# A change to a kernel

A Trainium2 kernel in raw Bass. Each change is traced through the code before it is run; then its result is given, and at the end why.

## The inputs

From the reference program:

~~~python
D_MODEL = 1024
BATCH = 1
SEQ = 512
DEPTH = 1
HEAD_DIM = 64
NORM_EPS = 1e-6
RWKV_HEADS = 8
RWKV_WIDTH = RWKV_HEADS * HEAD_DIM
LORA_DECAY = 64
LORA_AAA = 64
LORA_GATE = 128
RWKV_COLS = 3 * RWKV_WIDTH + LORA_DECAY + LORA_AAA + LORA_GATE
RWKV_SPLITS = (RWKV_WIDTH, 2 * RWKV_WIDTH, 3 * RWKV_WIDTH,
               3 * RWKV_WIDTH + LORA_DECAY, 3 * RWKV_WIDTH + LORA_DECAY + LORA_AAA)
RWKV_GN_EPS = 64e-5
CONV_WIDTH = 512
CONV_K = 3
CONV_COLS = 3 * CONV_WIDTH
ATTN_GROUPS = ((128, 1), (512, 4), (2048, 16))
HEADS_PER_GROUP = 4
ATTN_HEADS = HEADS_PER_GROUP * len(ATTN_GROUPS)
ATTN_WIDTH = ATTN_HEADS * HEAD_DIM
ATTN_COLS = 3 * ATTN_WIDTH
ATTN_OUT_WIDTH = HEADS_PER_GROUP * HEAD_DIM
ALIBI_MAX_EXP = 8.0
N_BRANCH = 3
GATE_COLS = N_BRANCH * D_MODEL
IN_COLS = RWKV_COLS + CONV_COLS + ATTN_COLS + GATE_COLS
IN_SPLITS = (RWKV_COLS, RWKV_COLS + CONV_COLS, RWKV_COLS + CONV_COLS + ATTN_COLS)
D_FF = ((8 * D_MODEL + 767) // 768) * 256
~~~

The reference program's inputs, by name, type and shape:

~~~text
x: float32 [1, 512, 1024]
norm_mix_pre: float32 [1, 1024]
norm_mix_post: float32 [1, 1024]
norm_ffn_pre: float32 [1, 1024]
norm_ffn_post: float32 [1, 1024]
w_in: float32 [1, 1024, 8704]
rwkv_mu: float32 [1, 1792]
rwkv_w0: float32 [1, 512]
rwkv_w_up: float32 [1, 64, 512]
rwkv_a0: float32 [1, 512]
rwkv_a_up: float32 [1, 64, 512]
rwkv_g_up: float32 [1, 128, 512]
rwkv_k_k: float32 [1, 512]
rwkv_k_a: float32 [1, 512]
rwkv_r_k: float32 [1, 8, 64]
rwkv_ln_w: float32 [1, 512]
rwkv_ln_b: float32 [1, 512]
conv_w: float32 [1, 3, 512]
w_branch: float32 [1, 1280, 1024]
w_out: float32 [1, 1024, 1024]
w_ffn_in: float32 [1, 1024, 5632]
w_ffn_out: float32 [1, 2816, 1024]
~~~

## The kernel

This version passes the check below. Parts that the changes do not touch are left out, as marked.

~~~python
import math
from contextlib import ExitStack
import concourse.bass as bass
from concourse import mybir
def hybrid_layer(nc, x, norm_mix_post, norm_ffn_pre, norm_ffn_post, w_in, rwkv_w_up, rwkv_a_up, rwkv_g_up,
                 rwkv_ln_w, rwkv_ln_b, w_branch, w_out, w_ffn_in, w_ffn_out, x_t, channel_params, out, spill):
    F = mybir.dt.float32
    R = mybir.dt.float32r
    I32 = mybir.dt.int32
    ALU = mybir.AluOpType
    ACT = mybir.ActivationFunctionType
    AX = mybir.AxisListType.X
    P = 128
    SEQ, D = x.shape[1], x.shape[2]
    NT = SEQ // P
    KT = D // P
    HD = 64
    RW = rwkv_ln_w.shape[1]
    NH = RW // HD
    NJ = RW // P
    CW = 512
    CJ = CW // P
    HG, NG, NK = 4, 3, 2
# ... lines 24 to 29 left out
    RT = 3 * NJ + 2
    GATE0 = w_in.shape[2] - 3 * D
    PROJ_T = GATE0 // P
    CONV_T = 0
    ATT_T = RT + 3 * CJ
    SPILL_CONV, SPILL_ATT, SPILL_GATE = 0, 3 * CJ, PROJ_T - RT
# ... lines 36 to 40 left out
    PITCH = SEQ + PAD
    LEVELS = 6
    SC = 256
    SLOT = KT * SC
    N_RWKV = RT * P // SC
# ... lines 46 to 54 left out
    S_FIN = S_OUT + N_OUT
# ... lines 56 to 60 left out
    C_W0 = C_MU + RT
    C_A0 = C_W0 + NJ
    C_KK = C_A0 + NJ
    C_KA = C_KK + NJ
# ... lines 65 to 75 left out
    with ExitStack() as ctx:
        top = [(nc.sbuf_base + 127) // 128 * 128]
        def size(shape):
            return (4 * math.prod(shape[1:]) + 31) // 32 * 32
        def fixed(name, shape, dt=F):
            t = nc.alloc_sbuf_tensor_at(name, shape, dt, offset=top[0])
            top[0] += size(shape)
            return t
        w_raw = fixed("w_raw", [P, 2, SLOT])
        w_hi = fixed("w_hi", [P, 2, SLOT], R)
        w_lo = fixed("w_lo", [P, 2, SLOT], R)
        AT_A = top[0]
        a_hi = fixed("a_hi", [P, KT, SEQ], R)
        a_lo = fixed("a_lo", [P, KT, SEQ], R)
        ident = fixed("ident", [P, P])
        causal_chunk = fixed("causal_chunk", [P, 4, HD])
        AT_RUN = top[0]
        chunk_run = fixed("chunk_run", [P, SEQ])
        head_rows = nc.alloc_sbuf_tensor_at("head_rows", [P, 2 * P], F, offset=top[0])
        level_mask = fixed("level_mask", [P, LEVELS, HD // 2])
        ident_pair = fixed("ident_pair", [P, HD])
# ... lines 97 to 102 stand in the diff
        small = fixed("small", [P, 128])
        RESIDUE = (nc.sbuf_base + 127) // 128 * 128 % 512
        ARENA = top[0] + (RESIDUE - top[0]) % 512
        def arena(name, shape, offset, dt=F):
            assert ARENA + offset + size(shape) <= nc.sbuf_usable_end, (name, offset)
            return nc.alloc_sbuf_tensor_at(name, shape, dt, offset=ARENA + offset), offset + size(shape)
# ... lines 109 to 111 left out
        AT_S = up32(RT * PITCH * 4)
        AT_C = up32((RT + CJ) * PITCH * 4)
        AT_Q = up32(ATT_T * PITCH * 4)
        y_c, AT_TAIL = arena("y_c", [P, 2, SEQ], AT_YC)
        causal, _ = arena("causal", [P, 2, P], AT_Q)
        wide_mask, _ = arena("wide_mask", [P, LEVELS, HD], AT_Q + 4 * 2 * P)
# ... lines 118 to 122 left out
        b_hi, o = arena("b_hi", [P, KT, SEQ], (AT_Q + 4 * 5 * P + 511) // 512 * 512, R)
        b_lo, o = arena("b_lo", [P, KT, SEQ], o, R)
# ... lines 125 to 127 left out
        bias_win, _ = arena("bias_win", [P, HG, 2 * P], AT_YC)
        bias_dil, AT_ROWS = arena("bias_dil", [P, HG, 2 * P], AT_TAIL)
# ... lines 130 to 137 left out
        skip_f, _ = arena("skip_f", [P, P], AT_ROWS + 4 * 2 * NJ * P)
        weights, _ = arena("weights", [P, NK, SEQ], AT_TAIL)
# ... lines 140 to 144 left out
        yb_hi, o = arena("yb_hi", [P, CJ, SEQ], (up32((CONV_T + CJ) * PITCH4) + 511) // 512 * 512, R)
        yb_lo, _ = arena("yb_lo", [P, CJ, PITCH], CONV_T * PITCH4, R)
        pt_buf, o = arena("pt_buf", [P, 2, 2 * SEQ], o)
        ya_hi_last, o = arena("ya_hi_last", [P, 1, SEQ], o, R)
# ... lines 149 to 151 left out
        ya_hi_pair = nc.alloc_sbuf_tensor_at("ya_hi_pair", [P, 2, SEQ], R, offset=AT_LORA)
        ya_hi_next = nc.alloc_sbuf_tensor_at("ya_hi_next", [P, 1, SEQ], R, offset=AT_RUN)
# ... lines 154 to 158 left out
        xm, o = arena("xm", [P, RT, P], AT_Q)
        sig, e = arena("sig", [P, 2, NJ, P], o)
        wt, _ = arena("wt", [P, NH, HD], o)
        cum, o = arena("cum", [P, NJ, P], e)
        tt, _ = arena("tt", [P, NH, HD], e)
        prev, o = arena("prev", [P, NJ, P], o)
        ep, o = arena("ep", [P, NJ, P], o)
        kk, e = arena("kk", [P, NJ, P], o)
# ... lines 167 to 183 stand in the diff
        yc_lo, o = arena("yc_lo", [P, 2, SEQ], o, R)
        assert o <= ATT_T * PITCH4
        g_att, o = arena("g_att", [P, KT, SEQ], up32((ATT_T + 2) * PITCH4))
        tmp, o = arena("tmp", [P, 2, SEQ], o)
        merged, o = arena("merged", [P, KT, SEQ], o)
        g_ab, o = arena("g_ab", [P, 2, 2, 2, SEQ], max(o, AT_TAIL))
        assert o <= (AT_TAIL + 4 * (5 * NH * HD + NJ * P + 2 * RW) + 512 + 511) // 512 * 512
# ... lines 191 to 196 left out
        BLK, HALF = KT // 2 * P, SEQ // 2
# ... lines 198 to 200 left out
        for i in range(N_FORMS):
            t, o = arena(f"form_hi_{i}", [P, KT // 2, HALF], o, R)
            form_hi.append(t)
            t, o = arena(f"form_lo_{i}", [P, KT // 2, HALF], o, R)
            form_lo.append(t)
        AT_FORM = lambda i: 4 * FT * SEQ + i * 4 * KT * HALF
        x1, _ = arena("x1", [P, NT, D], o)
        squares, row_at = arena("squares", [P, D], AT_FORM(S3))
        row, _ = arena("row", [P, D], row_at)
        gain_ffn, _ = arena("gain_ffn", [P, D], AT_FORM(A22))
        f_hi, f_lo = [], []
        for i in range(2):
            t, o = arena(f"f_hi_{i}", [P, 2, SEQ], AT_FORM(i), R)
            f_hi.append(t)
            t, o = arena(f"f_lo_{i}", [P, 2, SEQ], o, R)
            f_lo.append(t)
        a_norm, _ = arena("a_norm", [P, KT, SEQ], 4 * SEQ * 6)
        s_raw, _ = arena("s_raw", [P, 4, KT // 2, HALF], 4 * SEQ * 14)
        f_gate = nc.alloc_sbuf_tensor_at("f_gate", [P, SEQ], F, offset=AT_RUN)
        f_silu = nc.alloc_sbuf_tensor_at("f_silu", [P, SEQ], F, offset=AT_RUN + 4 * SEQ)
        def turned_over(name, shape, offset, dt=F):
            assert offset + size(shape) <= 2 * 4 * KT * SEQ
            return nc.alloc_sbuf_tensor_at(name, shape, dt, offset=AT_A + offset), offset + size(shape)
        late_hi, o = turned_over("late_hi", [P, 2, 3 * BLK], 0, R)
        late_lo, o = turned_over("late_lo", [P, 2, 3 * BLK], o, R)
# ... lines 226 to 230 left out
        first_late_hi, _ = arena("first_late_hi", [P, 3 * BLK], 4 * SEQ * 8, R)
        first_late_lo, _ = arena("first_late_lo", [P, 3 * BLK], 4 * SEQ * 11, R)
        t12_raw = nc.alloc_sbuf_tensor_at("t12_raw", [P, 2 * BLK], F, offset=AT_RUN)
        t4_first, _ = arena("t4_first", [P, 2, BLK], 4 * SEQ * 18)
        t12_first, _ = arena("t12_first", [P, 2 * BLK], 4 * SEQ * 14)
        t12_second, _ = arena("t12_second", [P, 2 * BLK], 4 * SEQ * 16)
        x1_wide, o = arena("x1_wide", [P, NT, D], 0)
        z_gained, o = arena("z_gained", [P, 2, D], o)
        ps = ctx.enter_context(nc.psum_tensor("ps", [P, 8, SEQ], F))
        class Signal:
            def __init__(self, name, per=1):
                self.sem, self.per = ctx.enter_context(nc.semaphore(name)), per
            def at(self, turn=0, k=0):
                return turn * self.per + k + 1
        def sem(name):
            return ctx.enter_context(nc.semaphore(name))
        raw_loaded = [sem("raw_loaded_even"), sem("raw_loaded_odd")]
        hi_ready, lo_ready, slot_used = sem("hi_ready"), sem("lo_ready"), sem("slot_used")
# ... lines 249 to 255 stand in the diff
        root_x_ready, rstd_x_ready, a_ready = sem("root_x_ready"), sem("rstd_x_ready"), sem("a_ready")
        ln_loaded, spilled = sem("ln_loaded"), [sem("spilled_even"), sem("spilled_odd")]
        win_loaded, dil_loaded, conv_loaded = sem("win_loaded"), sem("dil_loaded"), sem("conv_loaded")
        conv_step, scores_read = sem("conv_step"), sem("scores_read")
# ... lines 260 to 272 left out
        a_hi_ready, a_lo_ready = sem("a_hi_ready"), sem("a_lo_ready")
        proj_out = sem("proj_out")
        v_turned, v_ready = sem("v_turned"), sem("v_ready")
        scores_done, scores_max, probs_ready = sem("scores_done"), sem("scores_max"), sem("probs_ready")
        probs_turned, probs_t_ready, pv_done = sem("probs_turned"), sem("probs_t_ready"), sem("pv_done")
# ... lines 278 to 287 stand in the diff
        mt_done, mt_ready = Signal("mt_done", NH // 2), Signal("mt_ready", NH // 2)
        pairs_ready, halves_ready = Signal("pairs_ready"), Signal("halves_ready")
        excess_done, excess_turned = Signal("excess_done", LEVELS - 1), Signal("excess_turned", LEVELS - 2)
        cross_done, cross_ready = Signal("cross_done"), Signal("cross_ready")
        w_done, w_ready = Signal("w_done"), Signal("w_ready")
        x_done, x_ready = Signal("x_done", 2), Signal("x_ready", 2)
        u_done, u_ready = Signal("u_done", 2), Signal("u_ready", 2)
        s_done, s_ready = Signal("s_done", 2), Signal("s_ready", 2)
        y_done = Signal("y_done", 2)
        y_mid, y_sq, y_var = Signal("y_mid"), Signal("y_sq"), Signal("y_var")
        y_std, y_ready, y_turned, y_a_ready = Signal("y_std"), Signal("y_ready"), Signal("y_turned"), Signal("y_a_ready")
# ... lines 299 to 309 left out
                self.sem, self.base = earlier, used
        def after_turns(signal):
            return Later(signal.sem, NT * signal.per)
        mix_loaded = [Later(second_loaded[i], 16) for i in range(2, 4)]
        plain_lo_landed = [[sem(f"plain_lo_landed_{b}_{half}") for half in range(2)] for b in range(2)]
# ... lines 315 to 329 stand in the diff
        late_hi_made = after_turns(ops_ready)
        late_neg_made = after_turns(g_ready)
        late_lo_first = after_turns(rk_ready)
        plain_neg = after_turns(y_a_ready)
        p1_done = after_turns(toks_done)
        q5_done = after_turns(toks_ready)
        c11_done = after_turns(bonus_done)
        u2_done = after_turns(pairs_ready)
        c12_done = after_turns(halves_ready)
        u3_done = after_turns(cross_done)
        c21_done = after_turns(cross_ready)
        p1_kept = after_turns(w_done)
        q5_kept = after_turns(w_ready)
        y_less = after_turns(y_mid)
        gate1_made = after_turns(y_std)
        f1_made = after_turns(y_turned)
        gate2_made = after_turns(u_done)
# ... lines 347 to 371 left out
        at = lambda h, c: c if h < NH // 2 else 1 - c
# ... lines 373 to 407 left out
        row_scale = g_up
# ... lines 409 to 428 left out
        row_diag = lora_up[:].rearrange("p (t c) -> p t c", t=NT)
# ... lines 430 to 435 left out
        class Chain:
            def __init__(self, eng, s):
                self.eng, self.sem, self.base, self.k, self.per, self.turn = eng, s, 0, 0, 0, 0
            def link(self, ins):
                self.k += 1
                ins.then_inc(self.sem, 1)
                self.eng.wait_ge(self.sem, self.turn * self.per + self.base + self.k)
            def loop(self, per):
                self.base, self.k, self.per = self.base + self.k, 0, per
            def begin(self, turn):
                self.turn, self.k = turn, 0
            def end(self, turns):
                assert self.k == self.per, (self.k, self.per)
                self.base, self.k, self.per, self.turn = self.base + self.per * turns, 0, 0, 0
        @block.sync
        def _(sp):
# ... lines 452 to 456 left out
            def load(n, parts):
                b = par(n)
# ... lines 459 to 462 left out
            def par(n):
                return par.b
            half8 = lambda b: w_raw[:, b].rearrange("p (k c) -> p k c", k=KT)
            half2 = lambda b: w_raw[:, b].rearrange("p (k c) -> p k c", k=2)
            xt = x_t.rearrange("(k p) t -> p k t", p=P)
            for i, (k0, k1) in enumerate(PIECES):
                sp.dma_start(x_ct[:, k0:k1], xt[:, k0:k1]).then_inc(piece_loaded[i], 16)
# ... lines 470 to 478 stand in the diff
            FIRST_LATE = S_REST - 3
            with sp.Fori(1, FIRST_LATE // 2, 1) as i:
                for b in range(2):
                    par.b = b
                    load(i * 2 + b, [(half8(b), wi2[i, b])])
            sd = spill.rearrange("t p s -> p t s")
            sp.wait_ge(xm_ready.sem, NT)
# ... lines 486 to 488 left out
            for n in range(FIRST_LATE, S_REST + 2):
                par.b = n % 2
                load(n, [(half8(par.b), wi[n])])
# ... lines 492 to 496 left out
            for n in range(S_REST + 2, N_WIN):
                par.b = n % 2
                load(n, [(half8(par.b), wi[n])])
# ... lines 500 to 502 left out
            def load_merge(g):
                par.b = S_MERGE[g] % 2
                load(S_MERGE[g], [(half8(par.b), wb[:, 0:2 * NJ, g * SC:(g + 1) * SC])])
# ... lines 506 to 510 left out
            par.b = S_ATT % 2
            load(S_ATT, [(half2(par.b), wb[:, 2 * NJ:BT, :])])
# ... lines 513 to 527 left out
            for m in range(N_OUT):
                par.b = (S_OUT + m) % 2
                load(S_OUT + m, [(half2(par.b), wo[m])])
# ... lines 531 to 539 left out
            for n in range(N_PLAIN):
                par.b = (S_FIN + n) % 2
                dst = w_raw[:, par.b].rearrange("p (k half c) -> p k half c", k=KT, half=2)
                if n == N_PLAIN - 1:
                    lo_summed(sp, n - 2)
                    for half in range(2):
                        sp.dma_start(dst[:, :, half], wf2[n, half]).then_inc(raw_loaded[par.b], 16)
                else:
                    load(S_FIN + n, [(dst[:, :, 0], wf2[n, 0]), (dst[:, :, 1], wf2[n, 1])])
            def mix_raw_free(s):
                sp.wait_ge(b_lo_made.sem, b_lo_made.base + s + 1)
                sp.wait_ge(t4_made.sem, t4_made.base + s + 1)
# ... lines 552 to 563 left out
            for m in range(N_FOUT):
                par.b = (S_FOUT + m) % 2
                if m < 2:
                    mix_raw_free(N_MIX - 2 + m)
                    sp.dma_start(half2(par.b), wd[m]).then_inc(raw_loaded[par.b], 16)
                else:
                    load(S_FOUT + m, [(half2(par.b), wd[m])])
# ... lines 571 to 589 left out
        def _(pool):
# ... lines 591 to 593 left out
            def low(n, b):
                pool.wait_ge(hi_ready, n + 1)
                for q in range(LO_PARTS):
                    c = slice(q * SLOT // LO_PARTS, (q + 1) * SLOT // LO_PARTS)
                    g.tensor_tensor(w_lo[:, b, c], w_raw[:, b, c], w_hi[:, b, c].bitcast(F), ALU.subtract).then_inc(lo_ready, 1)
            for i, (k0, k1) in enumerate(PIECES):
# ... lines 600 to 604 left out
                g.tensor_tensor(w_lo[:, 0, c], w_raw[:, 0, c], w_hi[:, 0, c].bitcast(F),
                                ALU.subtract).then_inc(piece_lo_ready if k1 < KT else lo_ready, 1 if k1 < KT else LO_PARTS)
# ... lines 607 to 674 left out
            def b_low(s):
                b = mix_buf(s)
                pool.wait_ge(b_hi_made.sem, b_hi_made.base + s + 1)
                g.tensor_tensor(w_lo[:, b, 0:2 * BLK], w_raw[:, b, 0:2 * BLK], w_hi[:, b, 0:2 * BLK].bitcast(F),
                                ALU.subtract).then_inc(b_lo_made.sem, 1)
            def t12_low(s):
                b = mix_buf(s)
                pool.wait_ge(t12_hi_made.sem, t12_hi_made.base + s + 1)
                g.tensor_tensor(w_lo[:, b, 2 * BLK:], t12_of(s)[:], w_hi[:, b, 2 * BLK:].bitcast(F),
                                ALU.subtract).then_inc(t12_lo_made.sem, 1)
# ... lines 685 to 711 left out
        def _(act):
# ... lines 713 to 715 left out
            def high(n, loaded, b):
# ... lines 717 to 719 left out
                s.copy(w_hi[:, b], w_raw[:, b]).then_inc(hi_ready, 1)
            def root_mean_square(src, junk, c, root, squared, n, done):
                s.activation(junk, src, ACT.Square, accum_out=stat[:, c:c + 1]).then_inc(squared, 1)
# ... lines 723 to 725 left out
            def z_root_of(t, turn, slots):
                if t < NT - 1:
                    act.wait_ge(z_tile_done, turn * (NT - 1) + t + 1)
                else:
                    act.wait_ge(slot_used, slots)
                root_mean_square(z_of(t), squares[:], S_Z + t, (S_SIGMA, S_Z)[turn] + t, z_squared, turn * NT + t + 1, z_root)
# ... lines 732 to 734 left out
            def high_turned(t):
                for half in range(2):
                    act.wait_ge(turned, 2 * t + half + 1)
                    s.copy(a_hi[:, 4 * half:4 * half + 4, t * P:(t + 1) * P], turned_half(t, half)).then_inc(h_hi_ready, 1)
            k0, k1 = PIECES[0]
            act.dma_start(params[:, 0:N_PARAMS], channel_params).then_inc(params_loaded, 16)
# ... lines 741 to 744 left out
            act.wait_ge(params_loaded, 16)
            for i, (k0, k1) in enumerate(PIECES):
                act.wait_ge(piece_loaded[i], 32)
                c = slice(k0 * SC, k1 * SC)
                s.copy(w_hi[:, 0, c], w_raw[:, 0, c]).then_inc(piece_hi_ready if k1 < KT else hi_ready, 1)
# ... lines 750 to 755 left out
                s.copy(w_hi[:, 1, c], w_raw[:, 1, c]).then_inc(second_hi_ready if k1 < KT else hi_ready, 1)
            for k in range(KT):
                if k >= 3:
                    act.wait_ge(sq_added, k - 2)
                s.activation(sq_x[:, k % 2] if k else sq_sum[:], x_ct[:, k], ACT.Square).then_inc(sq_made, 1)
# ... lines 761 to 765 left out
            for i in range(NT):
# ... lines 767 to 769 left out
                s.copy(a_hi[:, 2 * i:2 * i + 2], x_ct[:, 2 * i:2 * i + 2]).then_inc(a_hi_ready, 1)
# ... lines 771 to 773 left out
            def rwkv(T):
                def need(sig_, k=0):
                    act.wait_ge(sig_.sem, sig_.at(T, k))
                def next_high(turn, k):
                    n = N_RWKV + k + 2
                    high(turn * PER_T + n, raw_value(n, turn, PER_T), n % 2)
                def copy_tile(q):
# ... lines 781 to 789 left out
                    if 0 <= tile < 3 * AJ and tile % AJ >= 2:
                        s.copy(spill_buf[:, b, half].rearrange("p (r i) -> p r i", r=STRIDE),
                               sort_tokens(ps[:, 6 + half])).then_inc(spill_copied, 1)
                    else:
                        s.copy(spill_buf[:, b, half], ps[:, 6 + half]).then_inc(spill_copied, 1)
# ... lines 795 to 799 left out
                        next_high(T, k)
                def evacuate(q):
                    copy_tile(q)
                    if q % 2:
                        spill_pair(q)
# ... lines 805 to 816 stand in the diff
                s.copy(g_tok[:, 0:NH // 2], g_ps[:, 0:NH // 2])
                for b in range(2):
                    last = s.copy(g_tok[own[b], NH // 2:NH], g_ps[other[b], NH // 2:NH])
                last.then_inc(g_ready.sem, 1)
                need(ssq_ready)
                s.activation(sq[:], sq[:], ACT.Sqrt).then_inc(norm_ready.sem, 1)
# ... lines 823 to 825 left out
                need(sums_run)
                s.activation(ep[:], cum[:], ACT.Exp, scale=-DECAY)
                s.activation(prev[:], prev[:], ACT.Exp, scale=-DECAY)
                s.activation(cum[:], cum[:], ACT.Exp, scale=DECAY).then_inc(exps_ready.sem, 1)
                need(rec_v_turned)
                for c in range(2):
                    last = s.copy(uv[own[c], c], ps[own[c], 4].rearrange("p (h c) -> p h c", h=NH))
# ... lines 833 to 836 left out
                for c in range(2):
                    last = s.copy(bk_tok[:, c], ps[:, 4 + c].rearrange("p (h c) -> p h c", h=NJ))
# ... lines 839 to 844 left out
                for half in range(2):
                    r = slice(HD * half, HD * half + HD // 2)
                    last = s.copy(by_bank(wt[r, :, HD // 2:HD]), ps[r, 0:2, 0:P].rearrange("p a (h t) -> p a h t", h=NH // 2))
                last.then_inc(w_ready.sem, 1)
                for c in range(2):
                    parts = [(at(h0, c), slice(h0, h0 + NH // 2)) for h0 in (0, NH // 2)]
                    need(x_done, c)
                    for b, hs in parts:
                        r = other[b]
                        js = slice(hs.start // 2, hs.stop // 2)
                        last = s.copy(xs[r, hs].rearrange("p (j e) v -> p j e v", e=2),
# ... lines 856 to 858 left out
                    for b, hs in parts:
                        r = other[b]
                        for e, landed in ((0, r), (1, own[b])):
                            last = s.copy(uv[r, b, hs.start + e:hs.stop:2],
# ... lines 863 to 874 left out
                s.activation(y2[:], y1[:], ACT.Square).then_inc(y_sq.sem, 1)
# ... lines 876 to 888 left out
                s.copy(dst[:, 0:NJ // 2], src[:, 0:NJ // 2])
                for b in range(2):
                    last = s.copy(dst[:, NJ // 2:NJ, own[b]], src[:, NJ // 2:NJ, other[b]])
# ... lines 892 to 899 left out
            def keep(i):
# ... lines 901 to 907 left out
                s.copy(spill_buf[:, b, half], ps[:, LEFT_BANK[i]]).then_inc(spill_copied, 1)
# ... lines 909 to 922 left out
            def turned_copy(u):
# ... lines 924 to 927 left out
                s.copy(pt_buf[:, u % 2, 0:n], ps[:, 4:6].rearrange("p a b -> p (a b)")[:, 0:n]).then_inc(probs_t_ready, 1)
            act.wait_ge(conv_step, 5)
            act.wait_ge(y_a_ready.sem, NT)
            for t in range(2 * NJ):
                s.copy(y_hi(t), y_part(t)).then_inc(y_hi_ready, 1)
# ... lines 933 to 959 left out
            def gate_att(part):
                act.wait_ge(g_att_loaded[part], 16)
                c = slice(part * half, part * half + half)
                s.activation(g_att[:, c], g_att[:, c], ACT.Sigmoid).then_inc(g_att_ready, 1)
            def gates(g):
                act.wait_ge(g_ab_loaded[g % 2], 32 * (g // 2 + 1))
                s.activation(g_ab[:, g % 2], g_ab[:, g % 2], ACT.Sigmoid).then_inc(g_ab_ready, 1)
# ... lines 967 to 969 left out
            for t in range(2 * NJ, BT):
                act.wait_ge(y_c_ready, t - 2 * NJ + 1)
                s.copy(y_hi(t), y_part(t)).then_inc(y_hi_ready, 1)
# ... lines 973 to 977 left out
            for g in range(N_MERGE):
# ... lines 979 to 982 left out
                s.copy(a_hi[:, 2 * g:2 * g + 2], merged[:, 2 * g:2 * g + 2]).then_inc(merged_ready, 1)
# ... lines 984 to 1013 left out
            def form_high(f):
# ... lines 1015 to 1018 left out
                s.copy(form_hi[f][:], form_raw(f)).then_inc(form_hi_ready.sem, 1)
            def b_high(m):
# ... lines 1021 to 1026 left out
                s.copy(w_hi[:, b, 0:2 * BLK], w_raw[:, b, 0:2 * BLK]).then_inc(b_hi_made.sem, 1)
            def t12_high(m):
# ... lines 1029 to 1033 left out
                s.copy(w_hi[:, mix_buf(m), 2 * BLK:], t12_of(m)[:]).then_inc(t12_hi_made.sem, 1)
            def late_high(m):
# ... lines 1036 to 1041 left out
                s.copy(late_hi_of(m)[:, 0:2 * BLK], w_raw[:, b, 2 * BLK:]).then_inc(late_hi_made.sem, 1)
                if m >= N_LATE_DVE:
                    s.activation(late_lo[:, m % 2, 0:2 * BLK], w_raw[:, b, 2 * BLK:], ACT.Copy, scale=-1.0).then_inc(late_neg_made.sem, 1)
            def t4_high(m):
                act.wait_ge(t4_made.sem, t4_made.base + m + 1)
# ... lines 1047 to 1050 left out
                s.copy(late_hi_of(m)[:, 2 * BLK:], t4_of(m)).then_inc(t4_hi_made.sem, 1)
            def keep_p1(m):
# ... lines 1053 to 1057 left out
                s.copy(c11_ps(m), x_ps(m)).then_inc(p1_kept.sem, 1)
            def keep_q5(m):
# ... lines 1060 to 1064 left out
                s.copy(q5_sb[:, m % 2], y_ps(m)).then_inc(q5_kept.sem, 1)
# ... lines 1066 to 1075 left out
            def f_high(m):
# ... lines 1077 to 1082 left out
                s.copy(f_hi[m % 2][:], f_all[:, 2 * m:2 * m + 2]).then_inc(f_hi_ready, 1)
# ... lines 1084 to 1158 left out
        def _(dve):
# ... lines 1160 to 1170 left out
            dve.wait_ge(params_loaded, 16)
# ... lines 1172 to 1174 left out
            for k in range(KT):
                dve.wait_ge(b_hi_ready, k + 1)
                v.scalar_tensor_tensor(out=b_lo[:, k], in0=x_ct[:, k], scalar=pre[k], in1=b_hi[:, k].bitcast(F),
                                       op0=ALU.mult, op1=ALU.subtract).then_inc(b_lo_ready, 1)
                for i, (k0, k1) in enumerate(PIECES):
                    if k == k1 - 1:
# ... lines 1181 to 1186 left out
                        v.tensor_tensor(w_lo[:, 1, c], w_raw[:, 1, c], w_hi[:, 1, c].bitcast(F),
                                        ALU.subtract).then_inc(second_lo_ready if k1 < KT else lo_ready, 1 if k1 < KT else LO_PARTS)
# ... lines 1189 to 1203 left out
            def low_part(i):
                dve.wait_ge(a_hi_ready, i + 1)
                k = slice(2 * i, 2 * i + 2)
                v.tensor_tensor(a_lo[:, k], x_ct[:, k], a_hi[:, k].bitcast(F), ALU.subtract).then_inc(a_lo_ready, 1)
            MIXED_AFTER = {N_RWKV - 3: (0, 2 * NJ), N_RWKV - 2: (2 * NJ, 3 * NJ), N_RWKV - 1: (3 * NJ, RT)}
            def mix_tokens(T, j0, j1):
# ... lines 1210 to 1221 left out
                for dst, (before, now) in parts:
                    last = v.tensor_tensor(dst, before, now, ALU.subtract)
                link(last)
                link(v.tensor_tensor(xm[:, js], xm[:, js], over(params[:, C_MU + j0:C_MU + j1], (P, j1 - j0, P)), ALU.mult))
# ... lines 1226 to 1280 left out
            mix_tokens(0, *MIXED_AFTER[N_RWKV - 1]).then_inc(xm_ready.sem, 1)
# ... lines 1282 to 1308 left out
            def rwkv(T):
                def need(sig_, k=0):
                    dve.wait_ge(sig_.sem, sig_.at(T, k))
                r_, k_, v_ = xm[:, 0:NJ], xm[:, NJ:2 * NJ], xm[:, 2 * NJ:3 * NJ]
                four = (P, NJ, P)
# ... lines 1314 to 1320 stand in the diff
                low_j, high_j = slice(0, NJ // 2), slice(NJ // 2, NJ)
                v.tensor_tensor(sig[:, :, low_j], z[:, :, low_j], base[:, :, low_j].broadcast_to((P, 2, NJ // 2, P)), ALU.add)
# ... lines 1323 to 1331 stand in the diff
                                          sig[:, 0].rearrange("p j t -> p (j t)"), 0.0, ALU.mult, ALU.add))
                v.tensor_tensor(prev[:], cum[:], sig[:, 0], ALU.subtract).then_inc(sums_run.sem, 1)
                link(v.tensor_tensor(k2[:], sig[:, 1], par(C_KA), ALU.mult))
                link(v.tensor_tensor(k2[:], k2[:], par(C_OMKA), ALU.add))
                link(v.tensor_tensor(k2[:], k2[:], k_, ALU.mult))
                need(norm_ready)
                link(v.reciprocal(sq[:], sq[:]))
                link(v.tensor_tensor(kk[:], kk[:], sq[:], ALU.mult))
                link(v.tensor_tensor(sq[:], kk[:], sig[:, 1], ALU.mult))
                need(exps_ready)
# ... lines 1342 to 1344 left out
                v.tensor_tensor(bkd[:, :, HD:HD + P], sq[:], cum[:], ALU.mult)
                v.scalar_tensor_tensor(out=ar[:, :, HD:HD + P], in0=kk[:], scalar=-1.0, in1=prev[:], op0=ALU.mult,
# ... lines 1347 to 1349 left out
                for c in range(2):
                    to = small[:, 64 + 8 * c:72 + 8 * c].rearrange("p (j h) -> p j h", h=2)
                    for j, js in ((0, low_j), (NJ // 2, high_j)):
                        v.tensor_tensor(to[:, js], ends[:, at(2 * j, c), js].broadcast_to((P, NJ // 2, 2)),
                                        head_ones[:, ::HD].unsqueeze(1).broadcast_to((P, NJ // 2, 2)), ALU.mult)
                link(v.tensor_tensor(rk[:], r_, k2[:], ALU.mult))
                v.tensor_tensor(rk[:], rk[:], par(C_RK), ALU.mult).then_inc(rk_ready.sem, 1)
# ... lines 1357 to 1414 left out
                else:
                    mix_tokens(T + 1, 0, RT).then_inc(xm_ready.sem, 1)
# ... lines 1417 to 1467 left out
            def softmax_input(p):
# ... lines 1469 to 1485 left out
                for u in (2 * p, 2 * p + 1):
                    pb = p_buf[:, u % 4].rearrange("p (n c) -> p n c", c=2 * P)
                    top = top_of(kind)[:, :, u % HG]
# ... lines 1489 to 1493 left out
                    v.tensor_scalar(less_top(u), top, -1.0, None, ALU.mult).then_inc(scores_max, 1)
            def low_parts(t0, t1):
                for t in range(t0, t1):
                    dve.wait_ge(y_hi_ready, t + 1)
                    v.tensor_tensor(y_lo(t), y_part(t), y_hi(t).bitcast(F), ALU.subtract).then_inc(y_lo_ready, 1)
# ... lines 1499 to 1517 left out
            v.tensor_tensor(token_blocks(weights[row4, 1]), unsort(ps[row4, 1]), token_blocks(top4),
                            ALU.subtract).then_inc(mix_max, 1)
# ... lines 1520 to 1543 left out
            for g in range(N_MERGE):
# ... lines 1545 to 1556 left out
                v.tensor_tensor(a_lo[:, 2 * g:2 * g + 2], pair, a_hi[:, 2 * g:2 * g + 2].bitcast(F), ALU.subtract).then_inc(a_lo_ready, 1)
# ... lines 1558 to 1576 left out
            def low_turned(t):
                for half in range(2):
# ... lines 1579 to 1581 left out
                    v.tensor_tensor(a_lo[:, k, c], turned_half(t, half), a_hi[:, k, c].bitcast(F), ALU.subtract).then_inc(h_lo_ready, 1)
# ... lines 1583 to 1635 left out
            def form_low(f):
                dve.wait_ge(form_hi_ready.sem, form_hi_ready.base + FORM_ORDER.index(f) + 1)
                v.tensor_tensor(form_lo[f][:], form_raw(f), form_hi[f][:].bitcast(F), ALU.subtract).then_inc(form_lo_made.sem, 1)
            def mixed_forms():
                dve.wait_ge(a_normed.sem, a_normed.base + 4)
                late_1, late_2 = a_norm[:, K1, LATE], a_norm[:, K2, LATE]
                v.tensor_tensor(s_block[S1], late_1, late_2, ALU.subtract).then_inc(s_made.sem, 1)
                dve.wait_ge(s_made.sem, s_made.base + 1)
                v.tensor_tensor(s_block[S2], s_block[S1], a_block[A11], ALU.subtract).then_inc(s_made.sem, 1)
                v.tensor_tensor(s_block[S3], a_block[A11], late_1, ALU.subtract).then_inc(s_made.sem, 1)
# ... lines 1646 to 1649 left out
            def t12(s):
                dve.wait_ge(mix_loaded[s % 2].sem, mix_loaded[s % 2].base + 32 * (s // 2 + 1))
                if s > 2:
                    dve.wait_ge(t12_lo_made.sem, t12_lo_made.base + s)
                    dve.wait_ge(t4_made.sem, t4_made.base + s)
# ... lines 1655 to 1660 left out
            def t4(s):
# ... lines 1662 to 1664 left out
                v.tensor_tensor(t4_of(s), t12_of(s)[:, BLK:], raw_block(s, 1), ALU.add).then_inc(t4_made.sem, 1)
            def t4_low(s):
                dve.wait_ge(t4_hi_made.sem, t4_hi_made.base + s + 1)
                v.tensor_tensor(late_lo_of(s)[:, 2 * BLK:], t4_of(s), late_hi_of(s)[:, 2 * BLK:].bitcast(F),
                                ALU.subtract).then_inc(t4_lo_made.sem, 1)
            def first_late_low(s):
                dve.wait_ge(late_hi_made.sem, late_hi_made.base + s + 1)
                v.tensor_tensor(late_lo_of(s)[:, 0:2 * BLK], w_raw[:, mix_buf(s), 2 * BLK:], late_hi_of(s)[:, 0:2 * BLK].bitcast(F),
                                ALU.subtract).then_inc(late_lo_first.sem, 1)
            def less_u2(s):
                dve.wait_ge(u2_done.sem, u2_done.base + s + 1)
                dve.wait_ge(q5_kept.sem, q5_kept.base + s + 1)
                v.tensor_tensor(y_ps(s), q5_sb[:, s % 2], x_ps(s), ALU.subtract).then_inc(y_less.sem, 1)
# ... lines 1678 to 1681 left out
            def up_of_2(s):
# ... lines 1683 to 1685 left out
                v.tensor_tensor(up_2[:], q5_sb[:, s % 2], x_ps(s), ALU.subtract).then_inc(up2_made.sem, 1)
# ... lines 1687 to 1691 left out
            def f_low(m):
                dve.wait_ge(f_hi_ready, m + 1)
                v.tensor_tensor(f_lo[m % 2][:], f_all[:, 2 * m:2 * m + 2], f_hi[m % 2][:].bitcast(F),
                                ALU.subtract).then_inc(f_lo_ready, 1)
# ... lines 1696 to 1766 left out
        def _(pe):
            t_ = nc.tensor
            def three(dst, w0, w1, a0, a1, first, last):
                t_.matmul(dst, w0, a0, start=first, stop=False)
                t_.matmul(dst, w0, a1, start=False, stop=False)
                return t_.matmul(dst, w1, a0, start=False, stop=last)
# ... lines 1773 to 1799 left out
            def turn_wide(t):
                for half in range(2):
# ... lines 1802 to 1804 left out
                    for k in range(KT // 2):
                        c = slice((4 * half + k) * P, (4 * half + k + 1) * P)
                        last = t_.transpose(ps[:, turn_bank(t, half), k * P:(k + 1) * P], x1_wide[:, t, c], ident[:])
# ... lines 1808 to 1816 left out
            for _ in range(N_WARM):
                t_.matmul(ps[:, 7, 0:P], all_ones[:], all_ones[:], start=True, stop=True)
# ... lines 1819 to 1821 left out
            for i, (k0, k1) in enumerate(PIECES):
                if i < TOGETHER:
# ... lines 1824 to 1826 left out
                    for m, c in enumerate(halves):
                        t_.matmul(ps[:, m], wh[:, k, c], b_hi[:, k], start=k == 0, stop=False)
                    pe.wait_ge(piece_lo_ready, i + 1)
                    for m, c in enumerate(halves):
                        t_.matmul(ps[:, m], wl[:, k, c], b_hi[:, k], start=False, stop=False)
                    pe.wait_ge(b_lo_ready, k + 1)
                    for m, c in enumerate(halves):
                        t_.matmul(ps[:, m], wh[:, k, c], b_lo[:, k], start=False, stop=False)
# ... lines 1835 to 1849 left out
            t_.matmul(ps[:, 6], all_ones[:], sq_sum[:], start=True, stop=True).then_inc(sum_done, 1)
            for n in range(2, N_RWKV):
                if n >= 3:
                    pe.wait_ge(proj_out, n - 2)
                if n == N_UNSCALED:
                    pe.wait_ge(a_lo_ready, NT)
# ... lines 1856 to 1862 stand in the diff
                def heads(t, h):
                    r = slice(HD * (h % 2), HD * (h % 2) + HD)
                    return t[r, h // 2]
                def part(h, half):
                    return ps[own[lands(h, half)], h // 4, h % 4 * (HD // 2):(h % 4 + 1) * (HD // 2)]
                steps = iter(range(2 * PER_T * KT * 3))
                def fill_steps(count):
                    for _ in range(count):
# ... lines 1871 to 1880 left out
                        last = t_.matmul(ps[:, 6 + half], w[:, kt, half * P:(half + 1) * P], a,
# ... lines 1882 to 1886 left out
                def loras(turn):
                    pe.wait_ge(lora_ready.sem, lora_ready.at(turn))
                    for j in range(NJ):
                        c = slice(j * P, (j + 1) * P)
                        for half in range(2):
# ... lines 1892 to 1899 stand in the diff
                        last = t_.transpose(ps[:, 4, j * P:(j + 1) * P], xm[:, 2 * NJ + j], ident[:])
                    last.then_inc(rec_v_turned.sem, 1)
                if T == 0:
                    fill(10)
                    loras(0)
                fill(2 if T == 0 else 6)
# ... lines 1906 to 1913 stand in the diff
                for dst, src in ((4, bkd[:, :, 0:P]), (5, bkd[:, :, P:2 * P])):
                    for j in range(NJ):
                        last = t_.transpose(ps[:, dst, j * P:(j + 1) * P], src[:, j], ident[:])
                last.then_inc(toks_done.sem, 1)
                need(g_ready)
                for j in range(NJ):
                    for c in range(2):
                        for h in (2 * j, 2 * j + 1):
                            col = j % 2 * 2 * P + c * P
                            last = t_.matmul(ps[:, mt_bank(h), col:col + P], heads(bkd, h)[:, c * P:(c + 1) * P],
# ... lines 1924 to 1931 left out
                for h in range(NH):
                    for half in range(2):
                        col = NJ * HD + h // 2
                        last = t_.matmul(ps[own[half], 3 + h % 2, col:col + 1], heads(rk, h)[:, own[half]],
                                         head_ones[own[h % 2], HD * (h % 2):HD * (h % 2) + 1], start=True, stop=True)
                last.then_inc(bonus_done.sem, 1)
                for h, half in FOUR_TILES:
                    last = t_.matmul(ps[own[lands(h, half)], h // 4, h % 4 * HD:(h % 4 + 1) * HD], mt[own[half], h, 2 - half],
                                     tt[own[half], h], start=True, stop=True)
                last.then_inc(excess_done.sem, 1)
                for h in range(NH):
                    for b in range(2):
                        last = t_.matmul(y_of(other[b], h, b), mt[own[b], h, 1 + b], uv[own[b], b, h], start=(h < 2), stop=False,
# ... lines 1945 to 1948 left out
                for lv in range(1, LEVELS - 1):
                    need(excess_turned, lv - 1)
                    for h, half in FOUR_TILES:
                        last = t_.matmul(part(h, half), wt[own[half], h], qb[own[half], h], start=True, stop=True)
                    last.then_inc(excess_done.sem, 1)
                    fill_steps(10 if lv < LEVELS - 2 else 4)
                def state_product(c):
                    for h in range(NH):
                        b = at(h, c)
                        for half in range(2):
                            col = b * P + half * HD
                            last = t_.matmul(y_of(own[half], h, b), heads(ar, h)[:, col:col + HD], state[own[h % 2], h // 2, h % 2],
# ... lines 1961 to 1963 left out
                for h, half in FOUR_TILES:
                    last = t_.matmul(part(h, half), mt[own[half], h, 2 - half], tt[own[half], h, 0:HD // 2], start=True, stop=True)
# ... lines 1966 to 1968 left out
                for h, half in TILES:
                    last = t_.matmul(ps[HD * half:HD * half + HD // 2, h // 4, h % 4 * (HD // 2):(h % 4 + 1) * (HD // 2)],
# ... lines 1971 to 1977 left out
                for c in range(2):
# ... lines 1979 to 1986 left out
                    for h in HEADS:
                        ru = other[at(h, c)]
                        lands_at = own[at(h, c)] if h % 2 else ru
                        last = t_.matmul(ps[lands_at, h % 2, h // 2 * HD:(h // 2 + 1) * HD], wt[ru, h], xs[ru, h], start=True, stop=True)
# ... lines 1991 to 1993 left out
                    for h in range(NH if (T, c) != (NT - 1, 1) else 0):
                        r, b = own[h % 2], at(h, c)
                        last = t_.matmul(ps[r, 1, h // 2 * HD:(h // 2 + 1) * HD], bk_tok[:, b, h // 2, r], uv[:, b, h],
# ... lines 1997 to 1999 left out
                    for h in HEADS:
                        b = at(h, c)
                        last = t_.matmul(y_of(own[b], h, b), mt[:, h, 3 * b], uv[:, b, h],
# ... lines 2003 to 2227 left out
            n, par = S_FIN + 1, (S_FIN + 1) % 2
# ... lines 2229 to 2233 left out
            by_channel(n, par, 2 * par, a_hi, a_lo, (1,)).then_inc(slot_used, 1)
# ... lines 2235 to 2253 left out
            def p1(s):
                form_ready(s, A11)
                pe.wait_ge(b_lo_made.sem, b_lo_made.base + s + 1)
# ... lines 2257 to 2370 left out
~~~

## The check

Each version is built for the chip and then run in the instruction-level simulator with its race detector on. The run must end, and the outputs must be finite and agree with the reference within bounds. A version can fail by a data race, a semaphore race, a deadlock, NaN or inf, wrong values, a read of memory that it has not written, or a refusal by the build. The simulator fills memory that was never written with NaN and refuses most reads of bytes that still belong to an earlier tile.

## Change 1, to the kernel above

~~~diff
--- before.py
+++ after.py
@@ -97,6 +97,7 @@
         head_ones = fixed("head_ones", [P, P])
         AT_LORA = top[0]
         lora_up = fixed("lora_up", [P, RW])
+        g_up_lo = nc.alloc_sbuf_tensor_at("g_up_lo", [P, RW], R, offset=top[0])
         g_up = fixed("g_up", [P, RW])
         params = fixed("params", [P, 68])
         stat = fixed("stat", [P, 64])
@@ -167,17 +168,22 @@
         qb, _ = arena("qb", [P, NH, HD // 2], o)
         sq, o = arena("sq", [P, NJ, P], e)
         xs, _ = arena("xs", [P, NH, HD], e)
+        gate_hi, e = arena("gate_hi", [P, P], o, R)
+        gate_lo, _ = arena("gate_lo", [P, P], e, R)
         k2, e = arena("k2", [P, NJ, P], o)
         ar, o = arena("ar", [P, NJ, 2 * P], e)
         bkd, o = arena("bkd", [P, NJ, 2 * P], o)
         uv, o = arena("uv", [P, 2, NH, HD], o)
         assert o <= AT_YC, (o, AT_YC)
+        sq_hi, _ = arena("sq_hi", [P, SEQ], AT_TAIL, R)
         rk, o = arena("rk", [P, NJ, P], AT_TAIL)
         state, o = arena("state", [P, NJ, 2, HD], o)
         g_tok, o = arena("g_tok", [P, NH, HD], o)
         y1, o = arena("y1", [P, NH, HD], o)
+        sq_lo, _ = arena("sq_lo", [P, SEQ], o, R)
         y2, o = arena("y2", [P, NH, HD], o)
-        ln_wb, o = arena("ln_wb", [P, 2, RW], o + 4 * NJ * P)
+        g_up_hi, o = arena("g_up_hi", [P, RW], o, R)
+        ln_wb, o = arena("ln_wb", [P, 2, RW], o)
         y_a, _ = arena("y_a", [P, NJ, SEQ], (o + 512 + 511) // 512 * 512)
         ya_lo, o = arena("ya_lo", [P, NJ, SEQ], (o + 512 + 511) // 512 * 512, R)
         yc_hi, o = arena("yc_hi", [P, 2, SEQ], (AT_C + 511) // 512 * 512, R)
@@ -249,7 +255,7 @@
         piece_loaded = [sem(f"piece_loaded_{i}") for i in range(len(PIECES))]
         second_loaded = [sem(f"second_loaded_{i}") for i in range(len(PIECES) - 1)] + [raw_loaded[1]]
         second_hi_ready, second_lo_ready = sem("second_hi_ready"), sem("second_lo_ready")
-        params_loaded, ups_loaded = sem("params_loaded"), sem("ups_loaded")
+        params_loaded, ups_ready = sem("params_loaded"), sem("ups_ready")
         piece_hi_ready, piece_lo_ready = sem("piece_hi_ready"), sem("piece_lo_ready")
         b_hi_ready, b_lo_ready, ones_ready = sem("b_hi_ready"), sem("b_lo_ready"), sem("ones_ready")
         sq_made, sq_added, sum_done = sem("sq_made"), sem("sq_added"), sem("sum_done")
@@ -278,10 +284,10 @@
         o_ready, stats_turned = sem("o_ready"), sem("stats_turned")
         mix_max, mix_exp, mix_den, spread = sem("mix_max"), sem("mix_exp"), sem("mix_den"), sem("spread")
         y_c_ready = sem("y_c_ready")
-        xm_ready, lora_ready, gate_ready = Signal("xm_ready"), Signal("lora_ready"), Signal("gate_ready")
+        xm_ready, lora_ready, gate_then_hi = Signal("xm_ready"), Signal("lora_ready"), Signal("gate_then_hi", 2)
         z_done, g_done = Signal("z_done"), Signal("g_done")
-        z_ready, sig_ready, sums_run, exps_ready = Signal("z_ready"), Signal("sig_ready"), Signal("sums_run"), Signal("exps_ready")
-        kk_ready, sq_ready, ssq_done, ssq_ready = Signal("kk_ready"), Signal("sq_ready"), Signal("ssq_done"), Signal("ssq_ready")
+        z_then_sq_lo, sig_ready, sums_run, exps_ready = Signal("z_then_sq_lo", 2), Signal("sig_ready"), Signal("sums_run"), Signal("exps_ready")
+        kk_then_gate_lo, sq_then_hi, ssq_done, ssq_ready = Signal("kk_then_gate_lo", 2), Signal("sq_then_hi", 2), Signal("ssq_done"), Signal("ssq_ready")
         norm_ready, ops_ready, g_ready, rk_ready = Signal("norm_ready"), Signal("ops_ready"), Signal("g_ready"), Signal("rk_ready")
         toks_done, toks_ready, bonus_done = Signal("toks_done"), Signal("toks_ready"), Signal("bonus_done")
         rec_v_turned, rec_v_kept = Signal("rec_v_turned"), Signal("rec_v_kept")
@@ -315,15 +321,15 @@
         late_lo_landed = [Later(sem(f"late_lo_landed_{i}"), 0) for i in range(2)]
         a_normed = after_turns(xm_ready)
         s_made = after_turns(lora_ready)
-        form_hi_ready = after_turns(gate_ready)
+        form_hi_ready = after_turns(gate_then_hi)
         form_lo_made = after_turns(z_done)
         b_hi_made = after_turns(g_done)
-        b_lo_made = after_turns(z_ready)
+        b_lo_made = after_turns(z_then_sq_lo)
         t1_made = after_turns(sig_ready)
         t2_made = after_turns(sums_run)
         t3_made = after_turns(exps_ready)
-        t4_made = after_turns(kk_ready)
-        t12_hi_made = after_turns(sq_ready)
+        t4_made = after_turns(kk_then_gate_lo)
+        t12_hi_made = after_turns(sq_then_hi)
         t12_lo_made = after_turns(ssq_done)
         t4_hi_made = after_turns(ssq_ready)
         t4_lo_made = after_turns(norm_ready)
@@ -470,9 +476,9 @@
                 if i > 0:
                     sp.dma_start(half8(0)[:, k0:k1], wi[0][:, k0:k1]).then_inc(piece_loaded[i], 16)
                 sp.dma_start(half8(1)[:, k0:k1], wi[1][:, k0:k1]).then_inc(second_loaded[i], 16)
-            sp.dma_start(lora_up[0:HD, :], rwkv_w_up[0]).then_inc(ups_loaded, 16)
-            sp.dma_start(lora_up[HD:P, :], rwkv_a_up[0]).then_inc(ups_loaded, 16)
-            sp.dma_start(g_up[:], rwkv_g_up[0]).then_inc(ups_loaded, 16)
+            sp.dma_start(lora_up[0:HD, :], rwkv_w_up[0]).then_inc(ups_ready, 16)
+            sp.dma_start(lora_up[HD:P, :], rwkv_a_up[0]).then_inc(ups_ready, 16)
+            sp.dma_start(g_up[:], rwkv_g_up[0]).then_inc(ups_ready, 16)
             sp.dma_start(ln_wb[:, 0], rwkv_ln_w.broadcast_to((P, RW))).then_inc(ln_loaded, 16)
             sp.dma_start(ln_wb[:, 1], rwkv_ln_b.broadcast_to((P, RW))).then_inc(ln_loaded, 16)
             wi2 = w_in[0].rearrange("(k p) (n two c) -> n two p k c", p=P, c=SC, two=2)
@@ -805,12 +811,18 @@
                 def lora_inputs(turn):
                     act.wait_ge(xm_ready.sem, xm_ready.at(turn))
                     s.activation(xm[0:HD, RT - 2], xm[0:HD, RT - 2], ACT.Tanh).then_inc(lora_ready.sem, 1)
-                    s.activation(xm[:, RT - 1], xm[:, RT - 1], ACT.Sigmoid).then_inc(gate_ready.sem, 1)
+                    s.activation(xm[:, RT - 1], xm[:, RT - 1], ACT.Sigmoid).then_inc(gate_then_hi.sem, 1)
+                    act.wait_ge(gate_then_hi.sem, gate_then_hi.at(turn))
+                    s.copy(gate_hi[:], xm[:, RT - 1]).then_inc(gate_then_hi.sem, 1)
                 if T == 0:
+                    act.wait_ge(ups_ready, 48)
+                    s.copy(g_up_hi[:], g_up[:]).then_inc(ups_ready, 1)
                     lora_inputs(0)
-                need(kk_ready)
-                s.activation(sq[:], kk[:], ACT.Square).then_inc(sq_ready.sem, 1)
-                need(z_ready)
+                need(kk_then_gate_lo)
+                s.activation(sq[:], kk[:], ACT.Square).then_inc(sq_then_hi.sem, 1)
+                need(sq_then_hi)
+                s.copy(sq_hi[:], sq[:].rearrange("p j t -> p (j t)")).then_inc(sq_then_hi.sem, 1)
+                need(z_then_sq_lo)
                 s.activation(sig[:], sig[:], ACT.Sigmoid).then_inc(sig_ready.sem, 1)
                 need(g_done)
                 g_ps = ps[:, 2].rearrange("p (h c) -> p h c", h=NH)
@@ -1314,7 +1326,12 @@
                 def par(c, n=NJ):
                     return over(params[:, c:c + n], (P, n, P))
                 need(xm_ready)
-                v.tensor_tensor(kk[:], k_, par(C_KK), ALU.mult).then_inc(kk_ready.sem, 1)
+                v.tensor_tensor(kk[:], k_, par(C_KK), ALU.mult).then_inc(kk_then_gate_lo.sem, 1)
+                if T == 0:
+                    dve.wait_ge(ups_ready, 49)
+                    v.tensor_tensor(g_up_lo[:], g_up[:], g_up_hi[:].bitcast(F), ALU.subtract).then_inc(ups_ready, 1)
+                need(gate_then_hi, 1)
+                v.tensor_tensor(gate_lo[:], xm[:, RT - 1], gate_hi[:].bitcast(F), ALU.subtract).then_inc(kk_then_gate_lo.sem, 1)
                 need(z_done)
                 z = ps[:, 0:2].rearrange("p a (j t) -> p a j t", j=NJ)
                 base = params[:, C_W0:C_W0 + 2 * NJ].rearrange("p (a j) -> p a j", a=2).unsqueeze(3)
@@ -1323,9 +1340,12 @@
                 for b in range(2):
                     last = v.tensor_tensor(sig[:, :, high_j, own[b]], z[:, :, high_j, other[b]],
                                            base[:, :, high_j].broadcast_to((P, 2, NJ // 2, HD)), ALU.add)
-                last.then_inc(z_ready.sem, 1)
+                last.then_inc(z_then_sq_lo.sem, 1)
+                need(sq_then_hi, 1)
+                v.tensor_tensor(sq_lo[:], sq[:].rearrange("p j t -> p (j t)"), sq_hi[:].bitcast(F),
+                                ALU.subtract).then_inc(z_then_sq_lo.sem, 1)
                 need(ssq_done)
-                need(sq_ready)
+                need(sq_then_hi)
                 v.tensor_scalar(sq[:], ps[:, 3].rearrange("p (j t) -> p j t", j=NJ), 1e-12, None, ALU.max).then_inc(ssq_ready.sem, 1)
                 need(sig_ready)
                 link(v.tensor_tensor_scan(cum[:].rearrange("p j t -> p (j t)"), chunk_run[:],
@@ -1856,7 +1876,7 @@
                 ahi, alo = (b_hi, b_lo) if n < N_UNSCALED else (a_hi, a_lo)
                 by_channel(n, n % 2, 2 * (n % 3), ahi, alo).then_inc(slot_used, 1)
             pe.wait_ge(consts_ready, 1)
-            pe.wait_ge(ups_loaded, 48)
+            pe.wait_ge(ups_ready, 48)
             def rwkv(T):
                 def need(sig_, k=0):
                     pe.wait_ge(sig_.sem, sig_.at(T, k))
@@ -1892,8 +1912,13 @@
                             last = t_.matmul(ps[:, half, c], lora_up[own[half], c], xm[own[half], RT - 2], start=True, stop=True)
                     last.then_inc(z_done.sem, 1)
                 def gate(turn):
-                    pe.wait_ge(gate_ready.sem, gate_ready.at(turn))
-                    t_.matmul(ps[:, 2], xm[:, RT - 1], g_up[:], start=True, stop=True).then_inc(g_done.sem, 1)
+                    pe.wait_ge(gate_then_hi.sem, gate_then_hi.at(turn, 1))
+                    pe.wait_ge(ups_ready, 49)
+                    t_.matmul(ps[:, 2], gate_hi[:], g_up_hi[:], start=True, stop=False)
+                    pe.wait_ge(ups_ready, 50)
+                    t_.matmul(ps[:, 2], gate_hi[:], g_up_lo[:], start=False, stop=False)
+                    pe.wait_ge(kk_then_gate_lo.sem, kk_then_gate_lo.at(turn, 1))
+                    t_.matmul(ps[:, 2], gate_lo[:], g_up_hi[:], start=False, stop=True).then_inc(g_done.sem, 1)
                 def turn_v(turn):
                     pe.wait_ge(xm_ready.sem, xm_ready.at(turn))
                     for j in range(NJ):
@@ -1906,8 +1931,10 @@
                 if T == 0:
                     gate(0)
                     turn_v(0)
-                need(sq_ready)
-                t_.matmul(ps[:, 3], head_ones[:], sq[:].rearrange("p j t -> p (j t)"), start=True, stop=True).then_inc(ssq_done.sem, 1)
+                need(sq_then_hi, 1)
+                t_.matmul(ps[:, 3], head_ones[:].bitcast(R), sq_hi[:], start=True, stop=False)
+                need(z_then_sq_lo, 1)
+                t_.matmul(ps[:, 3], head_ones[:].bitcast(R), sq_lo[:], start=False, stop=True).then_inc(ssq_done.sem, 1)
                 fill(28 if T == 0 else 30)
                 need(ops_ready)
                 need(rec_v_kept)
~~~

### Trace

1. The hunks in order.
 - Layout (fixed): `g_up_lo` (R) takes the offset of `g_up`.
 - Layout (arena): `gate_hi`/`gate_lo` at the start of `k2`; `sq_hi` at `rk`; `sq_lo` at `y2`; `g_up_hi` in the 4*NJ*P gap before `ln_wb`.
 - Semaphores: `ups_loaded` becomes `ups_ready`; `gate_then_hi`, `z_then_sq_lo`, `kk_then_gate_lo` and `sq_then_hi` become per=2, with the `after_turns` heirs renamed.
 - SP: three DMAs increment `ups_ready`.
 - ACT: writes `g_up_hi`, `gate_hi`, `sq_hi`.
 - DVE: writes `g_up_lo`, `gate_lo`, `sq_lo`.
 - PE: the gate becomes three fp32r matmuls into bank 2, and the square sum two into bank 3.

2. Sizes. RW=512, NJ=4, NH=8. `g_up_hi` is 2048 bytes and the gap was 4*4*128 = 2048, so `ln_wb` keeps its offset. `gate_hi` and `gate_lo` are 512 each, inside `k2`'s 2048. `sq_hi` is 2048, exactly `rk`; `sq_lo` is 2048, exactly `y2`. No total grows.

3. `ups_ready` counts. The DMAs give 48. ACT waits 48 and adds 1 (49); DVE waits 49 and adds 1 (50). Could 49 be met by part of a DMA? Its increments total 48, and ACT's unit starts only after all of them, so no. PE's waits of 48, 49 and 50 each have one meaning.

4. The paired signals. `at(T,k)` is 2T+k+1. For T=0, `kk` gives 1 and `gate_lo` 2; for T=3, 7 and 8. Both increments of each pair come from one engine: DVE for kk/gate_lo and z/sq_lo, ACT for gate/hi and sq/hi. Is the second ever allowed to finish first? `gate_hi` waits for the sigmoid, `sq_hi` for the square, and `gate_lo` stands after `kk` with a wait on ACT between. VectorE is strict FIFO by the Trainium skill's TensorE page, so the unit counts arrive in order. The heirs start at NT*2 = 8, and four turns give exactly 8.

5. `g_up_lo` over `g_up`: is this an in-place clash? DVE computes `g_up - g_up_hi` elementwise at equal addresses, fp32 size on both sides. ACT's read of `g_up` completed before 49. PE reads `g_up_lo` after 50. No other printed line reads `g_up` in between; `row_scale` is later use. The in-place form reads each element before replacing it; two SBUF tensor inputs rule out the two-port mode.

6. `gate_hi`/`gate_lo` against `k2`. Within a turn DVE writes `k2` after `need(ssq_done)`. The gate stands ahead of the ssq matmuls on PE, and the TensorE page says matmuls complete in program order, so the gate's reads are over. For the next turn, ACT writes `gate_hi` after `xm_ready(T+1)`, which the DVE signals in `mix_tokens(T+1)`, past its reads of `k2` for `rk` and the linked steps. The space is free by then.

7. `sq_hi` against `rk`. PE reads `rk` in the bonus products of turn T. ACT writes `sq_hi` in turn T+1, after its own `y_sq` work of turn T. That work follows `y_mid`, which needs the y products that PE issues after the bonus. In the other direction, DVE writes `rk` after `ssq_done`, when both `sq_hi` reads are complete.

8. `sq_lo` against `y2`. ACT writes `y2` late in turn T, long after `ssq_done`. Does something still read `y2` at T+1? DVE writes `sq_lo` only after `sq_then_hi.at(T+1,1)`, which ACT gives after all of its `rwkv(T)`. That includes the copy of the turned y, whose wait is not printed but must follow the transposes. The order stands as far as it is printed.

9. `sq` itself. ACT writes it, ACT copies it after its own wait, and DVE reads it for `sq_lo` after count 2T+2. DVE overwrites it after `ssq_done`, which rests on `z_then_sq_lo.at(T,1)`. Every reader is done.

10. First turn and `g_up_hi`. Might its bytes belong to `x_ct`, which DVE still reads in `low_part`? The offset of `x_ct` is left out. ACT's copy waits only for the 48. But `next_high` starts at n = N_RWKV+2 = 9, so weight slots up to 8 were converted by ACT earlier. Converting slot 8 overwrites the even half of `w_hi` and needs slot 6 used. PE reaches slot 6 only after `pe.wait_ge(a_lo_ready, NT)`. So the `x_ct` reads precede the copy even if the bytes meet. `sq_hi` comes later still. Whether another left-out tile uses the gap cannot be told.

11. Deadlock at T=0. ACT: `g_up_hi`, tanh, sigmoid, `gate_hi`. DVE: `kk`, `g_up_lo`, `gate_lo`, then `z_done`. PE: `loras(0)` gives `z_done`, then the gate, then it waits for `sq_hi`. ACT makes `sq` and `sq_hi` from `kk`. DVE adds z, then makes `sq_lo`. PE gives `ssq_done`. ACT's sigmoid needs only `z_then_sq_lo` at 1. The chain is acyclic.

12. Later turns. `gate(T+1)` now waits for DVE's `gate_lo` of turn T+1, so DVE must finish `rwkv(T)` first. If PE calls it before work that the tail of `rwkv(T)` on DVE needs, a cycle forms. The calls for T>0 are in left-out lines, so this stays an open risk and not a finding.

13. Operands and PSUM. The gate runs hi*hi with start, hi*lo, then lo*hi with stop, each [128,128] by [128,512], filling one bank. The ssq pair does the same in bank 3. The PSUM page says `first_mm` clears one bank, and interleaved fills use banks 6 and 7, so sums survive. `head_ones[:].bitcast(R)` has the same 4 bytes, and ones and zeros need no rounding. Whether the build asks that an fp32r operand be written as fp32r, the Trainium skill does not say. Every other printed R operand is written under an R name, so this is the oddest operand.

14. Values. Dropping lo*lo leaves an error near the size already accepted in `three`. `sq_hi + sq_lo` keeps the squares, and the mask is exact.

15. Weighing. No certain fault appears. The riskiest access is the reuse of `k2` for the gate halves, closed by `need(ssq_done)` and PE order. What remains is the bitcast of `head_ones` at the build and the unseen place of `gate(T+1)`. The forecast is a pass.

Verdict before the run: it passes the check (chance of passing: 70 in 100).

### Result

The version passed the check.

## Why change 1 passed

A near version read memory that it had not written, or went out of bounds:

~~~text
RuntimeError: Attempt to read data for sbuf tensor head_ones_r_60 (id: 17) accessed memory that's potentially conflicting with
  - head_ones_61 (line 81, 
~~~

From that version to this one:

~~~diff
--- before.py
+++ after.py
@@ -95,5 +95,4 @@
         level_mask = fixed("level_mask", [P, LEVELS, HD // 2])
         ident_pair = fixed("ident_pair", [P, HD])
-        head_ones_r = nc.alloc_sbuf_tensor_at("head_ones_r", [P, P], R, offset=top[0])
         head_ones = fixed("head_ones", [P, P])
         AT_LORA = top[0]
@@ -1934,7 +1933,7 @@
                     turn_v(0)
                 need(sq_then_hi, 1)
-                t_.matmul(ps[:, 3], head_ones_r[:], sq_hi[:], start=True, stop=False)
+                t_.matmul(ps[:, 3], head_ones[:].bitcast(R), sq_hi[:], start=True, stop=False)
                 need(z_then_sq_lo, 1)
-                t_.matmul(ps[:, 3], head_ones_r[:], sq_lo[:], start=False, stop=True).then_inc(ssq_done.sem, 1)
+                t_.matmul(ps[:, 3], head_ones[:].bitcast(R), sq_lo[:], start=False, stop=True).then_inc(ssq_done.sem, 1)
                 fill(28 if T == 0 else 30)
                 need(ops_ready)
~~~

The easiest place to break was the first operand of the square sum. The new matmuls take the ones mask as float32r beside `sq_hi` and `sq_lo`, yet by the message below its bytes belong to `head_ones`; the lines that write the mask are left out. The passing version reads `head_ones[:].bitcast(R)`, which is the same tensor with another dtype, so the bytes still belong to the name that wrote them.

The near version allocated `head_ones_r` at the same `top[0]` and read it in both matmuls. No line shown writes under that name. Its run stopped with a read of `head_ones_r_60` that is "potentially conflicting with" `head_ones_61`. The message names the pair, and the two differing hunks are the alias and its two reads. The rule comes from the message and the stated check: most reads of bytes owned by one tensor through another are refused.

`g_up_lo` also shares an offset, with `g_up`, but DVE writes it under its own name, and PE reads it only after `pe.wait_ge(ups_ready, 50)`. `sq_hi`, `sq_lo`, `gate_hi` and `gate_lo` are likewise written under their own names, and their count 2T+2 is awaited before each PE read. The chip was not run.

The trace in hindsight. The forecast was right. Steps 3, 5 and 9 carried most of it: the 48, 49, 50 chain and the paired counts recount correctly. Step 13 picked out `head_ones[:].bitcast(R)` as the oddest operand but asked only about dtype; it did not say that the bitcast keeps the read under the written name, which is what the near run tests. The pass settles that doubt and the deadlock doubt of step 12 in the simulator. Step 6 rests on left-out lines for turns after the first, where the call of `gate` is not printed; step 8 does for the turned copy, and step 10 for the place of `x_ct` and the value of `N_UNSCALED`.

To carry over. When a change to fp32r adds matmul operands over existing bytes, check for each one that those bytes are written under the name that is read: for the simulator's read check a bitcast of the written tensor keeps it, as with `head_ones` here, and a second allocation at the same offset needs its own write first.
